# A change to a kernel

A Trainium2 kernel in raw Bass. Each change is traced through the code before it is run; then its result is given, and at the end why.

## The inputs

From the reference program:

~~~python
D_MODEL = 1024
BATCH = 1
SEQ = 256
DEPTH = 2
N_A_LAYERS = DEPTH // 2
N_B_LAYERS = DEPTH - N_A_LAYERS
EPS = 1e-6
NEG_INF = -1e30
GDN_QK_HEADS = 8
GDN_V_HEADS = 16
GDN_HEAD_DIM = 128
GDN_QK_DIM = GDN_QK_HEADS * GDN_HEAD_DIM
GDN_V_DIM = GDN_V_HEADS * GDN_HEAD_DIM
GDN_CONV_DIM = 2 * GDN_QK_DIM + GDN_V_DIM
GDN_IN_DIM = GDN_CONV_DIM + GDN_V_DIM + 2 * GDN_V_HEADS
GDN_CONV_WIDTH = 4
GDN_CHUNK = 64
SWA_Q_HEADS = 16
SWA_KV_HEADS = 4
SWA_GROUP = SWA_Q_HEADS // SWA_KV_HEADS
SWA_HEAD_DIM = 64
SWA_WINDOW = 128
SWA_BLOCK = 128
REL_BUCKETS = 32
REL_MAX_DISTANCE = 128
D_FF = 2816
FFN_CONV_WIDTH = 3
DEPTH_2 = 1
CHUNK = 64
Q_BLOCK = 128
GLA_HEADS = 4
GLA_DK = 128
GLA_DV = 256
GLA_LOWRANK = 16
GLA_GATE_TEMP = 16.0
MLA_HEADS = 8
MLA_Q_LORA = 384
MLA_KV_LORA = 256
MLA_NOPE = 128
MLA_ROPE = 64
MLA_V = 128
ROPE_THETA = 10000.0
D_FF_2 = ((8 * D_MODEL // 3 + 255) // 256) * 256
NORM_EPS = 1e-6
D_IN = sum(IN_SPLITS)
GLA_WIDTH = GLA_HEADS * GLA_DV
def setup_inputs(seed=0):
    out = dict(first_inputs(seed))
    for name, value in second_inputs(seed + 1).items():
        if name != "x":
            out[name + "_2"] = value
    return out
def setup_inputs(seed=0):
    import zlib
    import numpy as np
    out = dict(_drawn_inputs(seed))
    spreads = {}
    factors = {'kv_norm_w': 6.245,
     'b_norm_w': 8.0,
     'b_sinks': 15.092,
     'gla_norm_2': 27.816,
     'q_norm_2': 8.0,
     'kv_norm_2': 8.0,
     'b_gate_2': 8.0,
     'post_mix_norm_2': 3.307,
     'pre_ffn_norm_2': 3.408,
     'post_ffn_norm_2': 49.477,
     'b_a2_2': 3.87}
    for name, (base, spread) in spreads.items():
        noise = np.random.default_rng([zlib.crc32(name.encode()), seed]).standard_normal(out[name].shape)
        drawn = base * np.exp(spread * noise) if base else spread * noise
        out[name] = jnp.asarray(drawn.astype(out[name].dtype))
    for name, factor in factors.items():
        out[name] = (out[name] * factor).astype(out[name].dtype)
    return out
~~~

## The kernel

This version passes the check below. Parts that the changes do not touch are left out, as marked.

~~~python
from contextlib import ExitStack
import numpy as np
import concourse.bass as bass
from concourse import mybir
F32 = mybir.dt.float32
F32R = mybir.dt.float32r
I32 = mybir.dt.int32
ALU = mybir.AluOpType
ACT = mybir.ActivationFunctionType
AX = mybir.AxisListType
P = 128
SEQ, NT = 256, 2
D, KD = 1024, 8
UNIT = 1024
RING = 6
EPS = 1e-6
BIG = 1e30
VH = 16
QKH = 8
HD = 128
# ... lines 21 to 23 left out
GH, GDV = 4, 256
MH = 8
QL, KVL = 384, 256
# ... lines 27 to 31 left out
BASE, _n = {}, 0
for _name, _count in PLAN:
    BASE[_name] = _n
    _n += _count
UNITS = _n
COLS = [("a_norm", 8), ("ffn0_norm", 8), ("kv_norm", 8), ("b_norm", 8), ("ffn1_norm", 8),
# ... lines 38 to 40 left out
COL, _n = {}, 0
for _name, _count in COLS:
    COL[_name] = _n
    _n += _count
NCOLS = _n
# ... lines 46 to 52 left out
class Named(dict):
    def __getattr__(self, name):
        return self[name]
def unit(k, i=0):
    return Named(u=k + RING * i, q=k // RING + i, s=k % RING,
                           first=isinstance(i, int) and k + RING * i < RING)
def build(nc, x, stream, cols, tabs, rows, w_a2, rel_table, positions, out, band_scratch):
    with ExitStack() as ctx:
        def sb(name, shape, dt=F32):
            return ctx.enter_context(nc.sbuf_tensor(name, shape, dt))
        def sem(name):
            return ctx.enter_context(nc.semaphore(name))
        def sems(stage, names):
            return Named(**{n: sem(f"{stage}_{n}") for n in names.split()})
        raw = sb("raw", [P, RING, UNIT])
        whi = sb("whi", [P, RING, UNIT], F32R)
        wlo = sb("wlo", [P, RING, UNIT], F32R)
        xhi = sb("xhi", [P, 16, SEQ], F32R)
        xlo = sb("xlo", [P, 16, SEQ], F32R)
        fhi = sb("fhi", [P, 2, SEQ], F32R)
        flo = sb("flo", [P, 2, SEQ], F32R)
        resid = sb("resid", [P, NT, D])
        scr = sb("scr", [P, NT, D])
        col = sb("col", [P, NCOLS])
        tab = sb("tab", [P, NTABS])
# ... lines 78 to 84 stand in the diff
            n = int(np.prod(shape))
            assert offset + n <= AREA, (offset, n)
            v = area[:, offset:offset + n]
            if len(shape) == 2:
                v = v.rearrange("p (a b) -> p a b", a=shape[0])
            if len(shape) == 3:
                v = v.rearrange("p (a b c) -> p a b c", a=shape[0], b=shape[1])
            return v, offset + n
        ps = [ctx.enter_context(nc.psum_tensor(f"bank{b}", [P, 512], F32)) for b in range(8)]
        def tabv(name):
            n = dict(TABS)[name]
            return tab[:, TAB[name]:TAB[name] + n]
# ... lines 97 to 99 left out
        ident, ones, tri = tabv("ident"), tabv("ones"), tabv("tri")
        landed = [sem(f"landed{s}") for s in range(RING)]
        hi_ready, lo_ready, unit_done = sem("hi_ready"), sem("lo_ready"), sem("unit_done")
# ... lines 103 to 121 left out
        def three(out_ap, a_hi, a_lo, b_hi, b_lo, start, stop):
# ... lines 123 to 149 stand in the diff
            def link(ins):
                n[0] += 1
                ins.then_inc(s, 1)
                eng.wait_ge(s, n[0])
            return link
# ... lines 155 to 167 stand in the diff
                 "gla": [("gla_norm", 0)], "mla": [(None, 8)], "mixed": [(None, 0)],
                 "ffn2": [("pre_ffn", 0)]}
        TR = sems("turn", "ready turned hi lo")
# ... lines 171 to 189 stand in the diff
                for name, slot in TURNS[key]:
# ... lines 191 to 193 left out
        def turn_dve(dve, key):
            for pair in range(4):
                n = len(TURNS[key])
                dve.wait_ge(TR.hi, TB[key].split + 2 * n * (pair + 1))
                for name, slot in TURNS[key]:
                    for k in (2 * pair, 2 * pair + 1):
                        dve.scalar_tensor_tensor(
                            xlo[:, slot + k, :], ps[4 + pair][:, k % 2 * SEQ:k % 2 * SEQ + SEQ],
                            weight_of(name, k), xhi[:, slot + k, :].bitcast(F32), ALU.mult,
                            ALU.subtract).then_inc(TR.lo, 1)
# ... lines 204 to 231 stand in the diff
        ffn_a, _o = carve(_o, 2, SEQ)
        ACC = [[ps[0][:], ps[1][:]], [ps[2][:], ps[3][:]]]
        def ffn_unit(f, j, i, what):
            b = BASE[f"ffn{f}"]
            if what == "down":
                return unit(b + 3 * j + 4 if j < NF - 1 else b + 3 * NF - 1, i)
            half = 0 if what == "gate" else 1
            return unit(b + half if j == 0 else b + 3 * j - 1 + half, i)
        def ffn_pe(pe, f, conv):
            s = FS[f]
            bank_free, per_tile = (s.conv, 2) if conv else (s.act, 1)
            def up(j, i, reused):
# ... lines 244 to 256 stand in the diff
            with pe.Fori(0, (NF - 2) // 2) as i:
# ... lines 258 to 337 left out
        CV = sems("qkv", "first tap conv silu square turned copied_v copied_k")
        GT = sems("gate", "copied ba exp absx logs g beta cum cum_copied")
        QK, _o = carve(0, 16, SEQ)
        V, _o = carve(_o, NT, VH * HD)
        _groups = _o
        cy, _o = carve(_groups, 2, SEQ)
        csq, _o = carve(_o, P)
        cvt, _o = carve(_o, 2, SEQ)
        cba, _o = carve(_o, SEQ)
        bufs = []
        _o = _groups
        for m in range(2):
            bufs.append([])
            for t in range(NT):
# ... lines 352 to 357 left out
# ... lines 358 to 367 stand in the diff
            refill(act, BASE["ba"])
            act.wait_ge(GT.ba, 1)
# ... lines 370 to 378 left out
        def gates_dve(dve):
# ... lines 380 to 389 left out
            dve.scalar_tensor_tensor(gs(G), gs(G), -1.0,
# ... lines 391 to 398 stand in the diff
            mm.then_inc(GT.ba, 1)
            for b in range(32 + 2):
# ... lines 401 to 410 left out
# ... lines 411 to 425 stand in the diff
                act.wait_ge(CV.conv, b + 1)
# ... lines 427 to 433 left out
            def sum_squares(b):
                act.wait_ge(CV.turned, b + 1)
                for t in range(NT):
# ... lines 437 to 443 stand in the diff
                if b >= 2:
                    act.wait_ge(CV.silu, b - 1)
# ... lines 446 to 453 left out
        def qkv_dve(dve):
# ... lines 455 to 461 stand in the diff
                for tap in (1, 2, 3):
                    ins = dve.scalar_tensor_tensor(y[:, tap:SEQ], src[:, 0:SEQ - tap],
# ... lines 464 to 468 left out
                if b == 9:
                    dve.wait_ge(GT.cum, 1)
                    dve_link(dve.tensor_copy(gsc[:, GC * 32:GC * 32 + 32], ps[7][:, 0:32]))
                    dve.tensor_tensor(gsc[:, DEC * 32:DEC * 32 + 32], ps[7][:, 32:64],
                                      gsc[:, GC * 32:GC * 32 + 32], ALU.subtract).then_inc(GT.cum_copied, 1)
# ... lines 474 to 485 stand in the diff
        def by_head(i, t, g):
            c = i * 32 + t * 16 + 4 * g
            return gsc[:, c:c + 4].unsqueeze(2).broadcast_to([P, 4, P])
        def scalar(i, t, h):
            c = i * 32 + t * 16 + h
            return gsc[:, c:c + 1]
        def heads(bank, n=P):
# ... lines 493 to 495 left out
        def flat(buf):
            return buf.rearrange("p h c -> p (h c)")
        def group_cols(x, t, g):
            return x[:, t, g * 512:g * 512 + 512].rearrange("p (h c) -> p h c", h=4)
        def slot_of(k):
            return (k + 8) % 16
        def delta_pe(pe):
# ... lines 503 to 508 left out
            for p in range(2):
                if p:
                    pe.wait_ge(DN.o, 4 * p)
                for m, t in BOTH:
                    g, tok = 2 * p + m, slice(t * P, t * P + P)
                    for kq in range(2):
                        k, q = QK[:, 2 * g + kq, tok], QK[:, 8 + 2 * g + kq, tok]
# ... lines 516 to 523 stand in the diff
                        b = bufs[m][t]
                        if lv == 0:
                            pe.wait_ge(DN.init, 4 * p + i + 1)
# ... lines 527 to 536 left out
                    for i, (m, t) in enumerate(BOTH):
# ... lines 538 to 543 left out
                        mm.then_inc(DN.tpm, 1)
                for i in range(4):
                    pe.wait_ge(DN.updated, (p * LEVELS + LEVELS - 1) * 4 + i + 1)
# ... lines 547 to 555 stand in the diff
                    g = 2 * p + m
                    pe.wait_ge(DN.vn1, g + 1)
# ... lines 558 to 620 left out
        def delta_act(act):
# ... lines 622 to 631 stand in the diff
                for n in range(4 * LEVELS):
                    m, t = BOTH[n % 4]
                    act.wait_ge(DN.flipped, 4 * LEVELS * p + n + 1)
# ... lines 635 to 648 left out
            def split(pair):
                if pair == 4:
                    act.wait_ge(unit_done, BASE["wout"])
                act.wait_ge(DN.turned, pair + 1)
                s = slot_of(2 * pair)
                act.activation(xhi[:, s:s + 2, :].rearrange("p a b -> p (a b)"),
                               ps[4 + pair % 4][:], ACT.Copy, scale=colv("out_norm")).then_inc(DN.hi, 1)
# ... lines 656 to 673 left out
        def delta_dve(dve):
            dve.wait_ge(IN.tabs, 16)
            for m, t in BOTH:
# ... lines 677 to 683 stand in the diff
                return gs(i).rearrange("p t (h r) -> p t h r", r=2)
            def shared(i, q=0):
                return gs(i)[:, :, 8 * q:8 * q + 8].unsqueeze(3).broadcast_to([P, NT, 8, 2])
# ... lines 687 to 707 stand in the diff
                    for h in range(4):
                        hh, c = 4 * g + h, h // 2 * 256
# ... lines 710 to 714 left out
                for lv in range(LEVELS):
# ... lines 716 to 724 left out
                    for i, (m, t) in enumerate(BOTH):
# ... lines 726 to 729 left out
                        else:
                            product = flat(b.Pm)
# ... lines 732 to 741 stand in the diff
                    dve_link(dve.tensor_tensor(b0.Pm, heads(XB_[m][0]), by_head(BRK, 0, g), ALU.mult))
                    dve.tensor_tensor(b0.T, b0.Pm, by_head(RKDEC, 0, g), ALU.mult).then_inc(DN.vn1, 1)
                for m, (b0, b1) in enumerate(bufs):
# ... lines 745 to 751 stand in the diff
                    g = 2 * p + m
                    dve.wait_ge(DN.o1p, g + 1)
# ... lines 754 to 759 left out
                for m, (b0, b1) in enumerate(bufs):
                    g = 2 * p + m
                    dve.wait_ge(DN.o2p, g + 1)
# ... lines 763 to 769 stand in the diff
                    dve.tensor_tensor(v, v, by_head(ORS, t, c), ALU.mult).then_inc(DN.normed, 1)
            def split(pair):
                dve.wait_ge(DN.hi, pair + 1)
                s = slot_of(2 * pair)
                dve.scalar_tensor_tensor(xlo[:, s:s + 2, :].rearrange("p a b -> p (a b)"),
                                         ps[4 + pair % 4][:], colv("out_norm"),
                                         xhi[:, s:s + 2, :].rearrange("p a b -> p (a b)").bitcast(F32),
                                         ALU.mult, ALU.subtract).then_inc(DN.lo, 1)
# ... lines 778 to 790 left out
        AT = sems("attn", "scores maxed exps turned copied outs sunk total inverse")
# ... lines 792 to 801 left out
        PARTS = (slice(0, P), slice(P, 384))
        att_stat = sb("att_stat", [P, 4 * 32])
        def att(i, n):
            return att_stat[:, i * 32:i * 32 + 2 * n].rearrange("p (h t) -> p h t", t=NT)
# ... lines 806 to 856 left out
        def attention_finish(dve, a, extra):
            n, b = a.heads, a.base
            dve.wait_ge(AT.exps, b + n)
# ... lines 860 to 873 stand in the diff
            skewed = bass.AP(tensor=band_scratch.tensor, offset=band_scratch.offset + P - 1,
                             ap=[[BANDX, P], [P * 384, AH], [1, SEQ]])
            act.dma_start(bias_, skewed).then_inc(SW.bias, 16)
# ... lines 877 to 888 stand in the diff
                weights_still(pe, unit(BASE["wq"] + b), [ps[(2 + b) % 4][:, 0:SEQ]], KD, 8)
# ... lines 890 to 903 left out
            def copy(last, dst, bank, scale=1.0):
                act.wait_ge(unit_done, last + 1)
                act.activation(dst, ps[bank][:, 0:SEQ], ACT.Copy, scale=scale).then_inc(SW.copied, 1)
# ... lines 907 to 930 left out
        def swa_dve(dve):
# ... lines 932 to 940 left out
            turn_dve(dve, "attn")
# ... lines 942 to 948 stand in the diff
        LA, _s1 = carve(_o, NT, 512)
        ST, _o = carve(_o, 2, GH * GDV)
        GG, _o = carve(_o, NT, D)
# ... lines 952 to 962 left out
        row_post, _t = carve(14336, D)
        row_ffn, _t = carve(_t, D)
# ... lines 965 to 979 stand in the diff
                tokens_still(pe, unit(BASE["ckv"] + k), [[ps[2 + t][:, 0:KVL]] for t in range(NT)],
# ... lines 981 to 1047 left out
            for i in range(2):
# ... lines 1049 to 1055 stand in the diff
            for i in range(2):
# ... lines 1057 to 1073 left out
            pe.wait_ge(MX.ya_used, 4)
            attention_pe(pe, mla, scores, lambda h, t: VM[:, t, h * P:h * P + P])
# ... lines 1076 to 1082 stand in the diff
                tokens_still(pe, unit(BASE["w2"] + k), ACC, [k], 512, xhi, xlo, k == 0, k == KD - 1)
            turn_pe(pe, "ffn2", scr)
            ffn_pe(pe, 2, False)
        def block2_act(act):
            def copy(last, dst, bank, func=ACT.Copy, scale=1.0, done=MX.copied):
                act.wait_ge(unit_done, last + 1)
# ... lines 1089 to 1096 stand in the diff
            for name, n, dst, b0, width in (("cq", 4, CQ, 0, QL), ("ckv", 2, CKV, 2, KVL)):
# ... lines 1098 to 1176 left out
                refill(act, BASE["omla"] + k)
# ... lines 1178 to 1192 stand in the diff
# ... lines 1193 to 1200 left out
            dve.scalar_tensor_tensor(LA, LA, 0.0, LT, ALU.min, ALU.subtract).then_inc(MX.la, 1)
# ... lines 1202 to 1208 stand in the diff
            dve.wait_ge(MX.decays, 1)
# ... lines 1210 to 1226 left out
            for c in range(2 * NT):
# ... lines 1228 to 1232 left out
                for h in range(GH):
# ... lines 1234 to 1236 left out
                    if c == 0:
                        ins = dve.tensor_copy(new, kv)
                    else:
# ... lines 1240 to 1255 stand in the diff
            part = scr[:, 0, :].rearrange("p (a b) -> p a b", a=4)
# ... lines 1257 to 1274 left out
            attention_finish(dve, mla, lambda: None)
# ... lines 1276 to 1295 stand in the diff
        ang, _o = carve(0, SEQ)
# ... lines 1297 to 1320 left out
        def start_dve(dve):
            dve.memset(rel[32:33, :], -BIG).then_inc(IN.scaled, 1)
            dve_link(dve.memset(band[0:16, :], 0.0))
            dve.wait_ge(IN.band_ps, 1)
# ... lines 1325 to 1333 stand in the diff
            c1, c2 = 6.28125, float(np.float32(int((2 * np.pi - 6.28125) * 2 ** 20) / 2 ** 20))
# ... lines 1335 to 1349 left out
        def _(sp):
# ... lines 1351 to 1355 left out
                    load_unit(sp, unit(k, i))
# ... lines 1357 to 1363 stand in the diff
        def _(pool):
# ... lines 1365 to 1371 left out
        @block.scalar
# ... lines 1373 to 1379 stand in the diff
# ... lines 1380 to 1385 left out
# ... lines 1386 to 1398 stand in the diff
        @block.tensor
        def _(pe):
# ... lines 1401 to 1445 left out
    for lv in range(LEVELS):
# ... lines 1447 to 1469 left out
    order = [g[0], v[0], g[1], v[1], d[0]]
# ... lines 1471 to 1479 left out
    w2 = f["w_in_2"][0]
# ... lines 1481 to 1525 left out
    cols = np.concatenate([c[name].astype(np.float32) for name, _ in COLS], 1)
# ... lines 1527 to 1547 left out
~~~

## The check

Each version is built for the chip and then run in the instruction-level simulator with its race detector on. The run must end, and the outputs must be finite and agree with the reference within bounds. A version can fail by a data race, a semaphore race, a deadlock, NaN or inf, wrong values, a read of memory that it has not written, or a refusal by the build. The simulator fills memory that was never written with NaN and refuses most reads of bytes that still belong to an earlier tile.

## Change 1, to the kernel above

~~~diff
--- before.py
+++ after.py
@@ -78,7 +78,7 @@
         cosT = sb("cosT", [P, SEQ])
         sinT = sb("sinT", [P, SEQ])
         small = sb("small", [P, 48])
-        stat = sb("stat", [P, 64])
+        stat = sb("stat", [P, 72])
         AREA = 19100
         area = sb("area", [P, AREA])
         def carve(offset, *shape):
@@ -123,27 +123,31 @@
             nc.tensor.matmul(out_ap, a_hi, b_hi, start=start, stop=False)
             nc.tensor.matmul(out_ap, a_hi, b_lo, start=False, stop=False)
             return nc.tensor.matmul(out_ap, a_lo, b_hi, start=False, stop=stop)
-        def weights_still(pe, n, outs, kts, xs):
+        def weights_still(pe, n, outs, kts, xs, split=None):
             pe.wait_ge(lo_ready, n.u + 1)
             i = 0
             for o in outs:
                 for k in range(kts):
+                    if split:
+                        pe.wait_ge(TR.lo, split(k))
                     w = slice(i * P, i * P + P)
                     mm = three(o, whi[:, n.s, w], wlo[:, n.s, w], xhi[:, xs + k, :], xlo[:, xs + k, :],
                                k == 0, k == kts - 1)
                     i += 1
             mm.then_inc(unit_done, 1)
-        def tokens_still(pe, n, banks, slots, width, ah, al, first, last):
+        def tokens_still(pe, n, banks, slots, width, ah, al, first, last, halves_first=False):
             pe.wait_ge(lo_ready, n.u + 1)
             halves = len(banks[0])
-            for t in range(NT):
+            order = [(t, h) for t in range(NT) for h in range(halves)]
+            if halves_first:
+                order = [(t, h) for h in range(halves) for t in range(NT)]
+            for t, h in order:
                 tok = slice(t * P, t * P + P)
-                for h in range(halves):
-                    for i, k in enumerate(slots):
-                        w0 = (i * halves + h) * width
-                        w = slice(w0, w0 + width)
-                        mm = three(banks[t][h], ah[:, k, tok], al[:, k, tok], whi[:, n.s, w],
-                                   wlo[:, n.s, w], first and i == 0, last and i == len(slots) - 1)
+                for i, k in enumerate(slots):
+                    w0 = (i * halves + h) * width
+                    w = slice(w0, w0 + width)
+                    mm = three(banks[t][h], ah[:, k, tok], al[:, k, tok], whi[:, n.s, w],
+                               wlo[:, n.s, w], first and i == 0, last and i == len(slots) - 1)
             mm.then_inc(unit_done, 1)
         def chain(eng, name):
             s, n = sem(name), [0]
@@ -155,13 +159,21 @@
         dve_link = chain(nc.vector, "dve_chain")
         act_link = chain(nc.scalar, "act_chain")
         root_tmp = sb("root_tmp", [P, 32])
-        def inverse_root(dve, y, w, eps, tmp):
-            dve_link(dve.tensor_scalar(w, w, eps, None, ALU.add))
+        def inverse_root(dve, y, w, n, eps, tmp):
+            dve_link(dve.tensor_scalar(w, w, 1.0 / n, eps, ALU.mult, ALU.add))
             dve_link(dve.tensor_scalar(tmp.bitcast(I32), w.bitcast(I32), 1, None, ALU.logical_shift_right))
             dve_link(dve.tensor_scalar(y.bitcast(I32), tmp.bitcast(I32), -1.0, float(0x5F3759DF), ALU.mult, ALU.add))
             for _ in range(3):
                 dve_link(dve.tensor_tensor(tmp, y, w, ALU.mult))
                 dve_link(dve.scalar_tensor_tensor(tmp, tmp, -0.5, y, ALU.mult, ALU.mult))
+                dve_link(dve.scalar_tensor_tensor(y, tmp, 1.5, y, ALU.add, ALU.mult))
+        def inverse_root_of_one(dve, y, w, n, eps, tmp):
+            dve_link(dve.tensor_scalar(w, w, -0.5 / n, -0.5 * eps, ALU.mult, ALU.add))
+            dve_link(dve.tensor_scalar(tmp.bitcast(I32), w.bitcast(I32), 1, None, ALU.logical_shift_right))
+            dve_link(dve.tensor_scalar(y.bitcast(I32), tmp.bitcast(I32), -1.0,
+                                       float(0x5F3759DF - 0x400000 + 0x40000000), ALU.mult, ALU.add))
+            for _ in range(3):
+                dve_link(dve.scalar_tensor_tensor(tmp, w, y, y, ALU.mult, ALU.mult))
                 dve_link(dve.scalar_tensor_tensor(y, tmp, 1.5, y, ALU.add, ALU.mult))
         TURNS = {"a": [("a_norm", 0)], "ffn0": [("ffn0_norm", 0)], "b": [("kv_norm", 0), ("b_norm", 8)],
                  "attn": [(None, 0)], "ffn1": [("ffn1_norm", 0)], "mix": [("pre_mix", 0)],
@@ -171,19 +183,27 @@
         TB, _i, _c = {}, 0, 0
         for _k, _v in TURNS.items():
             _c += 8 * len(_v)
-            TB[_k] = Named(ready=2 * _i, turned=4 * _i, split=_c - 8 * len(_v), done=_c)
+            TB[_k] = Named(ready=4 * _i, halves_first=_k in ("attn", "gla", "mla", "mixed"), turned=4 * _i, split=_c - 8 * len(_v), done=_c)
             _i += 1
         def weight_of(name, k):
             return 1.0 if name is None else colv(name, k % 2 if name == "gla_norm" else k)
         def turn_pe(pe, key, src):
-            for pair in range(4):
-                for t in range(NT):
-                    if pair == 0:
-                        pe.wait_ge(TR.ready, TB[key].ready + t + 1)
-                    for k in (2 * pair, 2 * pair + 1):
-                        c = k % 2 * SEQ + t * P
-                        mm = pe.transpose(ps[4 + pair][:, c:c + P], src[:, t, k * P:k * P + P], ident)
-                mm.then_inc(TR.turned, 1)
+            b = TB[key]
+            order = [(t, pair) for t in range(NT) for pair in range(4)]
+            if b.halves_first:
+                order = [(t, pair) for pair in range(4) for t in range(NT)]
+            for t, pair in order:
+                half = pair // 2
+                if pair % 2 == 0:
+                    pe.wait_ge(TR.ready, b.ready + 1 + (2 * half + t if b.halves_first else 2 * t + half))
+                for k in (2 * pair, 2 * pair + 1):
+                    c = k % 2 * SEQ + t * P
+                    mm = pe.transpose(ps[4 + pair][:, c:c + P], src[:, t, k * P:k * P + P], ident)
+                if t == NT - 1:
+                    mm.then_inc(TR.turned, 1)
+        def split_of(key, copy=0):
+            n = len(TURNS[key])
+            return lambda k: TB[key].split + 2 * n * (k // 2) + 2 * copy + k % 2 + 1
         def turn_act(act, key):
             for pair in range(4):
                 act.wait_ge(TR.turned, TB[key].turned + pair + 1)
@@ -204,28 +224,31 @@
         NORMS = {k: i for i, k in enumerate(["a", "ffn0", "b", "ffn1", "final", "mix", "post_mix",
                                              "ffn2", "post_ffn"])}
         squares, rescaled = sem("squares"), sem("rescaled")
-        def norm_act(act, key, ready, value, src=resid):
-            st = 4 * NORMS[key]
+        HALVES = [(t, h, slice(h * 512, h * 512 + 512)) for t in range(NT) for h in range(2)]
+        def norm_act(act, key, ready, value, src=None):
+            for i, (t, h, cols) in enumerate(HALVES):
+                st = 8 * NORMS[key] + i
+                act.wait_ge(ready, value(t, h))
+                act.activation(scr[:, t, cols], src[t][h] if src else resid[:, t, cols], ACT.Square,
+                               accum_out=stat[:, st:st + 1]).then_inc(squares, 1)
+        def norm_dve(dve, key, row=None, src=None):
+            n, base = NORMS[key], 8 * NORMS[key]
             for t in range(NT):
-                act.wait_ge(ready, value(t))
-                act.activation(scr[:, t, :], src[:, t, :], ACT.Square,
-                               accum_out=stat[:, st + t:st + t + 1]).then_inc(squares, 1)
-        def norm_dve(dve, key, row=None, src=resid):
-            i, st = NORMS[key], 4 * NORMS[key]
-            dve.wait_ge(squares, NT * (i + 1))
-            inverse_root(dve, stat[:, st + 2:st + 4], stat[:, st:st + 2], D * EPS, root_tmp[:, 0:2])
-            for t in range(NT):
-                r = stat[:, st + 2 + t:st + 3 + t]
-                ins = dve.tensor_scalar(scr[:, t, :], src[:, t, :], r, float(D) ** 0.5, ALU.mult, ALU.mult)
-                if row is None:
-                    ins.then_inc(TR.ready, 1)
-                elif key == "final":
-                    dve_link(ins)
-                    dve.tensor_tensor(resid[:, t, :], scr[:, t, :], row, ALU.mult).then_inc(rescaled, 1)
-                else:
-                    dve_link(ins)
-                    dve_link(dve.tensor_tensor(scr[:, t, :], scr[:, t, :], row, ALU.mult))
-                    dve.tensor_tensor(resid[:, t, :], resid[:, t, :], scr[:, t, :], ALU.add).then_inc(rescaled, 1)
+                a, b, r = (stat[:, base + i:base + i + 1] for i in (2 * t, 2 * t + 1, 4 + 2 * t))
+                tmp = stat[:, base + 5 + 2 * t:base + 6 + 2 * t]
+                dve.wait_ge(squares, 4 * n + 2 * t + 2)
+                dve_link(dve.tensor_tensor(a, a, b, ALU.add))
+                inverse_root_of_one(dve, r, a, D, EPS, tmp)
+                for h in range(2):
+                    cols = slice(h * 512, h * 512 + 512)
+                    x, y = resid[:, t, cols], scr[:, t, cols]
+                    if row is None:
+                        dve.tensor_scalar(y, x, r, None, ALU.mult).then_inc(TR.ready, 1)
+                    elif src is None:
+                        dve.scalar_tensor_tensor(x, x, r, row[:, cols], ALU.mult, ALU.mult).then_inc(rescaled, 1)
+                    else:
+                        dve_link(dve.scalar_tensor_tensor(y, src[t][h], r, row[:, cols], ALU.mult, ALU.mult))
+                        dve.tensor_tensor(x, x, y, ALU.add).then_inc(rescaled, 1)
         FS = {f: sems(f"ffn{f}", "first tap conv silu act hi lo resid") for f in range(3)}
         ffn_g, _o = carve(AREA - 6 * SEQ, 2, SEQ)
         ffn_v, _o = carve(_o, 2, SEQ)
@@ -244,13 +267,13 @@
                 for half, what in enumerate(("gate", "val")):
                     if reused:
                         pe.wait_ge(bank_free, per_tile * (j - 2) + 2 * per_tile * i + (half + 1 if conv else 1))
-                    weights_still(pe, ffn_unit(f, j, i, what), [ps[4 + j % 2 * 2 + half][:, 0:SEQ]], KD, 0)
+                    weights_still(pe, ffn_unit(f, j, i, what), [ps[4 + j % 2 * 2 + half][:, 0:SEQ]], KD, 0,
+                                  None if reused or j or half else split_of(f"ffn{f}"))
             def down(j, i, first=False, last=False):
                 pe.wait_ge(s.lo, j + 2 * i + 1)
                 p = j % 2
                 tokens_still(pe, ffn_unit(f, j, i, "down"), ACC, [0], 512, fhi[:, p:p + 1, :],
                              flo[:, p:p + 1, :], first, last)
-            pe.wait_ge(TR.lo, TB[f"ffn{f}"].done)
             up(0, 0, False)
             up(1, 0, False)
             down(0, 0, first=True)
@@ -358,10 +381,10 @@
                 bufs[m].append(b_)
         K1, _o = carve(_o, QKH, P)
         Z = carve(_groups, 2, NT * 512)[0]
-        gsc = sb("gsc", [P, 17 * 32])
+        gsc = sb("gsc", [P, 18 * 32])
         def gs(i, heads=16):
             return gsc[:, i * 32:i * 32 + 32].rearrange("p (t h) -> p t h", t=NT)
-        BETA, G, GC, EGC, NEGC, DEC, RK, NK, BRK, RK2B, RKDEC, ROQ, SSQ, TMP, TMP2, OSS, ORS = range(17)
+        BETA, G, GC, EGC, NEGC, DEC, RK, NK, BRK, RK2B, RKDEC, ROQ, SSQ, TMP, TMP2, OSS, ORS, NGC = range(18)
         def gates_act(act):
             act.wait_ge(unit_done, BASE["ba"] + 1)
             act.activation(cba[0:32, :], ps[0][0:32, 0:SEQ], ACT.Copy).then_inc(GT.copied, 1)
@@ -391,8 +414,7 @@
                                      small[:, 16:32].unsqueeze(1).broadcast_to([P, NT, 16]), ALU.mult,
                                      ALU.mult).then_inc(GT.g, 1)
         def qkv_pe(pe):
-            pe.wait_ge(TR.lo, TB["a"].done)
-            weights_still(pe, unit(BASE["ba"]), [ps[0][:, 0:SEQ]], KD, 0)
+            weights_still(pe, unit(BASE["ba"]), [ps[0][:, 0:SEQ]], KD, 0, split_of("a"))
             pe.wait_ge(GT.copied, 1)
             for t in range(NT):
                 mm = pe.transpose(ps[7][:, t * 32:t * 32 + 32], cba[0:32, t * P:t * P + P], ident[0:32, 0:32])
@@ -411,15 +433,15 @@
                 c = b - 2
                 if c >= 0:
                     pe.wait_ge(CV.silu, c + 1)
-                    if 2 <= c < 10:
-                        pe.wait_ge(CV.copied_k, c - 1)
-                    elif c >= 18:
-                        pe.wait_ge(CV.copied_v, c - 17)
-                    elif c >= 2:
-                        pe.wait_ge(CV.square, 2 * c - 2)
+                    if 3 <= c < 11:
+                        pe.wait_ge(CV.copied_k, c - 2)
+                    elif c >= 19:
+                        pe.wait_ge(CV.copied_v, c - 18)
+                    elif c >= 3:
+                        pe.wait_ge(CV.square, 2 * c - 4)
                     for t in range(NT):
                         src = QK[:, c, t * P:t * P + P] if c < 16 else cvt[:, c % 2, t * P:t * P + P]
-                        mm = pe.transpose(ps[5 + c % 2][:, t * P:t * P + P], src, ident)
+                        mm = pe.transpose(ps[4 + c % 3][:, t * P:t * P + P], src, ident)
                     mm.then_inc(CV.turned, 1)
         def qkv_act(act):
             def finish(b):
@@ -437,7 +459,7 @@
                     if b or t:
                         act.wait_ge(CV.square, 2 * b + t)
                     c = SSQ * 32 + t * 16 + b
-                    act.activation(csq, ps[5 + b % 2][:, t * P:t * P + P], ACT.Square,
+                    act.activation(csq, ps[4 + b % 3][:, t * P:t * P + P], ACT.Square,
                                    accum_out=gsc[:, c:c + 1]).then_inc(CV.square, 1)
             for b in range(32):
                 act.wait_ge(unit_done, BASE["qkv"] + b + 1)
@@ -455,7 +477,7 @@
             def copy_v(b):
                 dve.wait_ge(CV.turned, b + 1)
                 dve.tensor_copy(V[:, :, (b - 16) * P:(b - 15) * P],
-                                ps[5 + b % 2][:, 0:SEQ].rearrange("p (t c) -> p t c", t=NT)).then_inc(CV.copied_v, 1)
+                                ps[4 + b % 3][:, 0:SEQ].rearrange("p (t c) -> p t c", t=NT)).then_inc(CV.copied_v, 1)
             for b in range(32):
                 src, y = ps[(b + 1) % 4], cy[:, b % 2, :]
                 dve.wait_ge(CV.first, b + 1)
@@ -474,12 +496,12 @@
                 if 4 <= b < 12:
                     h = b - 4
                     dve.wait_ge(CV.square, 2 * h + 2)
-                    dve.tensor_copy(K1[:, h, :], ps[5 + h % 2][:, 0:P]).then_inc(CV.copied_k, 1)
+                    dve.tensor_copy(K1[:, h, :], ps[4 + h % 3][:, 0:P]).then_inc(CV.copied_k, 1)
                 if b >= 19:
                     copy_v(b - 3)
             for b in (29, 30, 31):
                 copy_v(b)
-        DN = sems("delta", "setup diff decay mat init prod masked tpm updated flipped tt r1 vn1p vn1 o1p s1p s1 kqs r2 "
+        DN = sems("delta", "setup decay mat init prod masked tpm updated flipped tt r1 vn1p vn1 o1p s1p s1 kqs r2 "
                   "vn2p vn2 o2p o squares normed cleared gated z_silu turned hi lo resid exps")
         XB_, YB_ = ((ps[0], ps[2]), (ps[4], ps[6])), ((ps[1], ps[3]), (ps[5], ps[7]))
         BOTH = [(m, t) for m in range(2) for t in range(NT)]
@@ -516,8 +538,9 @@
                         pe.matmul(XB_[m][t][:, kq * 256:kq * 256 + P], k, k, start=True, stop=True)
                         pe.matmul(XB_[m][t][:, kq * 256 + P:kq * 256 + 256], k, q, start=True, stop=True)
                     for h in range(4):
-                        mm = pe.matmul(YB_[m][t][:, h * P:h * P + P],
-                                       scalar(G, t, 4 * g + h).broadcast_to([P, P]), tri, start=True, stop=True)
+                        pe.matmul(YB_[m][t][:, h * P:h * P + P],
+                                  scalar(G, t, 4 * g + h).broadcast_to([P, P]), tri, start=True, stop=False)
+                        mm = pe.matmul(YB_[m][t][:, h * P:h * P + P], ident, tabv("future"), start=False, stop=True)
                     mm.then_inc(DN.setup, 1)
                 for lv in range(LEVELS):
                     for i, (m, t) in enumerate(BOTH):
@@ -547,9 +570,10 @@
                     flip(p, LEVELS - 1, i)
                 pe.wait_ge(DN.tt, 4 * LEVELS * (p + 1))
                 for m, (b0, b1) in enumerate(bufs):
-                    pe.wait_ge(DN.r1, 2 * p + m + 1)
+                    pe.wait_ge(DN.r1, 4 * p + 2 * m + 1)
                     for h in range(4):
-                        mm = pe.matmul(XB_[m][0][:, h * P:h * P + P], b0.TT[:, h, :], b0.M[:, h, :],
+                        mm = pe.matmul(XB_[m][0][:, h * P:h * P + P], b0.TT[:, h, :],
+                                       V[:, 0, (2 * p + m) * 512 + h * P:(2 * p + m) * 512 + h * P + P],
                                        start=True, stop=True)
                     mm.then_inc(DN.vn1p, 1)
                 for m, (b0, b1) in enumerate(bufs):
@@ -622,10 +646,17 @@
             act.wait_ge(GT.cum_copied, 1)
             act.activation(gsc[:, EGC * 32:EGC * 32 + 32], gsc[:, GC * 32:GC * 32 + 32], ACT.Exp).then_inc(DN.exps, 1)
             act.activation(gsc[:, DEC * 32:DEC * 32 + 32], gsc[:, DEC * 32:DEC * 32 + 32], ACT.Exp).then_inc(DN.exps, 1)
+            act.wait_ge(DN.exps, 3)
             for p in range(2):
                 for i, (m, t) in enumerate(BOTH):
-                    act.wait_ge(DN.diff, 4 * p + i + 1)
-                    act.activation(flat(bufs[m][t].T), flat(bufs[m][t].T), ACT.Exp).then_inc(DN.decay, 1)
+                    act.wait_ge(DN.setup, 4 * p + i + 1)
+                    if p:
+                        act.wait_ge(DN.o, 4)
+                    for h in range(4):
+                        hh = 8 * p + 4 * m + h
+                        ins = act.activation(bufs[m][t].T[:, h, :], YB_[m][t][:, h * P:h * P + P], ACT.Exp,
+                                             bias=scalar(NGC, t, hh))
+                    ins.then_inc(DN.decay, 1)
                 for i, (m, t) in enumerate(BOTH):
                     act.wait_ge(DN.mat, 4 * p + i + 1)
                     act.activation(bufs[m][t].T, ident.unsqueeze(1).broadcast_to([P, 4, P]), ACT.Copy).then_inc(DN.init, 1)
@@ -677,7 +708,7 @@
                 dve.memset(bufs[m][t].Pm, 0.0).then_inc(DN.cleared, 1)
             w, rk, nk = (gsc[:, i * 32:i * 32 + 32] for i in (SSQ, RK, NK))
             dve.wait_ge(CV.square, 32)
-            inverse_root(dve, rk, w, EPS, root_tmp[:])
+            inverse_root(dve, rk, w, 1, EPS, root_tmp[:])
             dve_link(dve.tensor_tensor(nk, w, rk, ALU.mult))
             dve.wait_ge(DN.exps, 2)
             def pairs(i):
@@ -687,21 +718,12 @@
             dve_link(dve.tensor_tensor(pairs(BRK), pairs(BETA), shared(RK), ALU.mult))
             dve_link(dve.tensor_tensor(pairs(RK2B), pairs(BRK), shared(RK), ALU.mult))
             dve_link(dve.tensor_tensor(pairs(RKDEC), pairs(DEC), shared(RK), ALU.mult))
+            dve.tensor_scalar(gs(NGC), gs(GC), -1.0, None, ALU.mult).then_inc(DN.exps, 1)
             dve_link(dve.tensor_scalar(gs(NEGC), gs(EGC), -1.0, None, ALU.mult))
             dve_link(dve.tensor_copy(pairs(TMP), shared(NK)))
             dve_link(dve.tensor_copy(pairs(ROQ), shared(RK, 1)))
             dve_link(dve.tensor_scalar(gs(ROQ), gs(ROQ), float(HD) ** -0.5, None, ALU.mult))
             for p in range(2):
-                for i, (m, t) in enumerate(BOTH):
-                    g, b = 2 * p + m, bufs[m][t]
-                    dve.wait_ge(DN.setup, 4 * p + i + 1)
-                    if p:
-                        dve.wait_ge(DN.o, 4)
-                    for h in range(4):
-                        ins = dve.scalar_tensor_tensor(b.T[:, h, :], YB_[m][t][:, h * P:h * P + P],
-                                                       scalar(GC, t, 4 * g + h), tabv("future"),
-                                                       ALU.subtract, ALU.min)
-                    ins.then_inc(DN.diff, 1)
                 for i, (m, t) in enumerate(BOTH):
                     g, b = 2 * p + m, bufs[m][t]
                     dve.wait_ge(DN.decay, 4 * p + i + 1)
@@ -732,10 +754,10 @@
                             dve.wait_ge(DN.masked, p * LEVELS * 4 + i + 1)
                         left = blocks(flat(b.T), s, 0)
                         dve.tensor_tensor(left, left, blocks(product, s, 0), ALU.subtract).then_inc(DN.updated, 1)
-                for m, (b0, b1) in enumerate(bufs):
-                    g = 2 * p + m
-                    dve.tensor_tensor(b0.M, group_cols(V, 0, g), by_head(TMP, 0, g), ALU.mult).then_inc(DN.r1, 1)
-                    dve_link(dve.tensor_tensor(b1.M, group_cols(V, 1, g), by_head(TMP, 1, g), ALU.mult))
+                    if 1 <= lv <= 4:
+                        m, t = BOTH[lv - 1]
+                        v = group_cols(V, t, 2 * p + m)
+                        dve.tensor_tensor(v, v, by_head(TMP, t, 2 * p + m), ALU.mult).then_inc(DN.r1, 1)
                 for m, (b0, b1) in enumerate(bufs):
                     g = 2 * p + m
                     dve.wait_ge(DN.vn1p, g + 1)
@@ -745,7 +767,8 @@
                     g = 2 * p + m
                     dve.wait_ge(DN.kqs, g + 1)
                     dve_link(dve.tensor_tensor(b1.Pm, heads(XB_[m][1]), by_head(NEGC, 1, g), ALU.mult))
-                    dve.tensor_tensor(b1.M, b1.M, b1.Pm, ALU.add).then_inc(DN.r2, 1)
+                    dve.wait_ge(DN.r1, 4 * p + 4)
+                    dve.tensor_tensor(b1.M, group_cols(V, 1, g), b1.Pm, ALU.add).then_inc(DN.r2, 1)
                     dve.wait_ge(DN.r2, g + 1)
                     dve_link(dve.tensor_tensor(b1.Pm, heads(YB_[m][1]), by_head(EGC, 1, g), ALU.mult))
                 for m in range(2):
@@ -763,7 +786,7 @@
                     dve_link(dve.tensor_tensor(b1.Pm, heads(XB_[m][1]), b1.Pm, ALU.add))
                     dve.tensor_tensor(group_cols(V, 1, g), b1.Pm, by_head(ROQ, 1, g), ALU.mult).then_inc(DN.o, 1)
             dve.wait_ge(DN.squares, 32)
-            inverse_root(dve, gsc[:, ORS * 32:ORS * 32 + 32], gsc[:, OSS * 32:OSS * 32 + 32], HD * EPS, root_tmp[:])
+            inverse_root(dve, gsc[:, ORS * 32:ORS * 32 + 32], gsc[:, OSS * 32:OSS * 32 + 32], HD, EPS, root_tmp[:])
             for c in range(4):
                 for t in range(NT):
                     v = group_cols(V, t, c)
@@ -860,14 +883,14 @@
             extra()
             dve_link(dve.reciprocal(att(3, n), att(1, n)))
             dve.wait_ge(AT.outs, b + n)
-            for t in range(NT):
-                for half in range(2):
-                    hs = n // 2
-                    ins = dve.tensor_tensor(
+            hs = n // 2
+            for half in range(2):
+                for t in range(NT):
+                    dve.tensor_tensor(
                         a.AO[:, t, half * 512:half * 512 + 512].rearrange("p (h c) -> p h c", h=hs),
                         ACC[t][half].rearrange("p (h c) -> p h c", h=hs),
-                        att(3, n)[:, half * hs:half * hs + hs, t:t + 1].broadcast_to([P, hs, a.width]), ALU.mult)
-                ins.then_inc(TR.ready, 1)
+                        att(3, n)[:, half * hs:half * hs + hs, t:t + 1].broadcast_to([P, hs, a.width]),
+                        ALU.mult).then_inc(TR.ready, 1)
         SW = sems("swa", "bias row_final row_b cleared copied resid")
         def swa_load(act):
             act.wait_ge(IN.band_out, 16)
@@ -877,12 +900,12 @@
             act.dma_start(row_final, rows["final"].broadcast_to([P, D])).then_inc(SW.row_final, 16)
             act.dma_start(row_b_a2, rows["b_a2"].broadcast_to([P, 512])).then_inc(SW.row_b, 16)
         def swa_pe(pe):
-            pe.wait_ge(TR.lo, TB["b"].done)
             for b in range(2):
-                weights_still(pe, unit(BASE["kv"] + b), [ps[b][:, 0:SEQ]], KD, 0)
+                weights_still(pe, unit(BASE["kv"] + b), [ps[b][:, 0:SEQ]], KD, 0, None if b else split_of("b"))
             for k in range(2):
                 tokens_still(pe, unit(BASE["kv"] + 2 + k), [[ps[4][:, 0:SEQ]], [ps[5][:, 0:SEQ]]],
                              [4 * k + i for i in range(4)], SEQ, xhi, xlo, k == 0, k == 1)
+            pe.wait_ge(TR.lo, TB["b"].done)
             for b in range(8):
                 if b >= 2:
                     pe.wait_ge(SW.copied, b + 1 if b >= 4 else b - 1)
@@ -942,7 +965,7 @@
             add_residual(dve, BASE["wo"] + KD - 1, SW.resid)
         MX = sems("mix", "w_a2 row_gate row_post row_ffn copied la_made la_x la_ln la suffix decays kdec "
                   "c_squares c_ready c_turned c_hi c_lo gates_in sigmoid kv state o o_squares up_copied "
-                  "rope_made roped ya_used w2_copied")
+                  "rope_made roped ya_used")
         GV, _o = carve(0, NT, D)
         GK, _o = carve(_o, NT, 512)
         GQT, _o = carve(_o, GH, SEQ)
@@ -965,15 +988,14 @@
         QP, _t = carve(16384, 4, SEQ)
         W_A2, _t = carve(17408, 512)
         KP, _t = carve(17920, SEQ)
-        MIXED = carve(0, NT, D)[0]
         mla = Named(heads=MH, width=P, share=1, base=AH, S=swa.S, PT=swa.PT, AO=carve(6144, NT, D)[0])
         DC = att_stat[:, 0:16]
         OSQ, CSQ = att_stat[:, 32:48], att_stat[:, 64:72]
         CHUNKS = ("gk0", "gv0", "gv1", "gg0", "gg1", "gates0", "gates1", "gates2", "gates3")
         def block2_pe(pe):
             turn_pe(pe, "mix", scr)
-            pe.wait_ge(TR.lo, TB["mix"].done)
             for k in range(4):
+                pe.wait_ge(TR.lo, split_of("mix")(2 * k + 1))
                 tokens_still(pe, unit(BASE["cq"] + k), [[ps[t][:, 0:QL]] for t in range(NT)], [2 * k, 2 * k + 1],
                              QL, xhi, xlo, k == 0, k == 3)
             for k in range(2):
@@ -1049,7 +1071,7 @@
                 pe.wait_ge(MX.up_copied, 4 + 2 * i)
                 banks = (ps[6], ps[7]) if i == 0 else (ps[4], ps[5])
                 weights_still(pe, unit(BASE["kn"] + i), [b[:, c:c + SEQ] for b in banks for c in (0, SEQ)], 2, 11)
-            pe.wait_ge(TR.ready, TB["gla"].ready + 2)
+            pe.wait_ge(TR.ready, TB["gla"].ready + 4)
             for i in range(2):
                 tokens_still(pe, unit(BASE["vm"] + i), ACC, [11 + i], 512, xhi, xlo, i == 0, i == 1)
             pe.wait_ge(MX.up_copied, 10)
@@ -1076,7 +1098,8 @@
             turn_pe(pe, "mla", mla.AO)
             for k in range(KD):
                 pe.wait_ge(TR.lo, TB["mla"].split + k + 1)
-                tokens_still(pe, unit(BASE["omla"] + k), ACC, [8 + k], 512, xhi, xlo, k == 0, k == KD - 1)
+                tokens_still(pe, unit(BASE["omla"] + k), ACC, [8 + k], 512, xhi, xlo, k == 0, k == KD - 1,
+                             halves_first=True)
             turn_pe(pe, "mixed", GA)
             for k in range(KD):
                 pe.wait_ge(TR.lo, TB["mixed"].split + k + 1)
@@ -1089,8 +1112,8 @@
                 act.activation(dst, bank, func, scale=scale).then_inc(done, 1)
             act.wait_ge(FS[1].resid, 1)
             act.dma_start(W_A2[0:16, :], w_a2).then_inc(MX.w_a2, 16)
-            norm_act(act, "final", FS[1].resid, lambda t: 2 * t + 2)
-            norm_act(act, "mix", rescaled, lambda t: t + 1)
+            norm_act(act, "final", FS[1].resid, lambda t, h: 2 * t + h + 1)
+            norm_act(act, "mix", rescaled, lambda t, h: 2 * t + h + 1)
             turn_act(act, "mix")
             act.dma_start(scr[:].rearrange("p t c -> p (t c)"),
                           rows["b_gate"].broadcast_to([P, 2 * D])).then_inc(MX.row_gate, 16)
@@ -1178,15 +1201,11 @@
             turn_act(act, "mixed")
             for k in range(KD):
                 refill(act, BASE["w2"] + k)
-            for i in range(4):
-                copy(BASE["w2"] + 7, MIXED[:, i // 2, i % 2 * 512:i % 2 * 512 + 512], ACC[i // 2][i % 2], done=MX.w2_copied)
-            norm_act(act, "post_mix", MX.w2_copied, lambda t: 2 * t + 2, MIXED)
-            norm_act(act, "ffn2", rescaled, lambda t: t + 3)
+            norm_act(act, "post_mix", unit_done, lambda t, h: BASE["ffn2"], ACC)
+            norm_act(act, "ffn2", rescaled, lambda t, h: 5 + 2 * t + h)
             turn_act(act, "ffn2")
             ffn_act(act, 2, False)
-            for i in range(4):
-                copy(UNITS - 1, MIXED[:, i // 2, i % 2 * 512:i % 2 * 512 + 512], ACC[i // 2][i % 2], done=MX.w2_copied)
-            norm_act(act, "post_ffn", MX.w2_copied, lambda t: 2 * t + 6, MIXED)
+            norm_act(act, "post_ffn", unit_done, lambda t, h: UNITS, ACC)
         def block2_dve(dve):
             dve.wait_ge(SW.row_final, 16)
             norm_dve(dve, "final", row_final)
@@ -1202,7 +1221,7 @@
             dve.wait_ge(MX.c_squares, 4)
             for i, (src, width) in enumerate(((CQ, QL), (CKV, KVL))):
                 ss, r = CSQ[:, 2 * i:2 * i + 2], CSQ[:, 4 + 2 * i:6 + 2 * i]
-                inverse_root(dve, r, ss, width * EPS, root_tmp[:, 0:2])
+                inverse_root(dve, r, ss, width, EPS, root_tmp[:, 0:2])
                 for t in range(NT):
                     ins = dve.tensor_scalar(src[:, t, :], src[:, t, :], r[:, t:t + 1], None, ALU.mult)
             ins.then_inc(MX.c_ready, 1)
@@ -1240,16 +1259,15 @@
                         ins = dve.scalar_tensor_tensor(new, old, DC[:, i:i + 1], kv, ALU.mult, ALU.add)
                 ins.then_inc(MX.state, 1)
             dve.wait_ge(MX.o_squares, 8)
-            inverse_root(dve, OSQ[:, 8:16], OSQ[:, 0:8], GDV * EPS, root_tmp[:, 0:8])
-            for t in range(NT):
-                for half in range(2):
+            inverse_root(dve, OSQ[:, 8:16], OSQ[:, 0:8], GDV, EPS, root_tmp[:, 0:8])
+            for half in range(2):
+                for t in range(NT):
                     i = 8 + t * GH + half * 2
                     o = OG[:, t, half * 512:half * 512 + 512]
                     dve_link(dve.tensor_tensor(o.rearrange("p (h c) -> p h c", h=2),
                                                ACC[t][half].rearrange("p (h c) -> p h c", h=2),
                                                OSQ[:, i:i + 2].unsqueeze(2).broadcast_to([P, 2, GDV]), ALU.mult))
-                    ins = dve.tensor_tensor(o, o, GG[:, t, half * 512:half * 512 + 512], ALU.mult)
-                ins.then_inc(TR.ready, 1)
+                    dve.tensor_tensor(o, o, GG[:, t, half * 512:half * 512 + 512], ALU.mult).then_inc(TR.ready, 1)
             dve.wait_ge(MX.rope_made, 1)
             dve.wait_ge(IN.rope, 1)
             dve.wait_ge(IN.sin, 2)
@@ -1276,20 +1294,19 @@
             turn_dve(dve, "mla")
             dve.wait_ge(unit_done, BASE["omla"] + KD)
             dve.wait_ge(MX.ya_used, 4)
-            for t in range(NT):
-                for half in range(2):
+            for half in range(2):
+                for t in range(NT):
                     a, b = (g[:, t, half * 512:half * 512 + 512] for g in (GA, GB))
                     dve_link(dve.tensor_tensor(b, b, ACC[t][half], ALU.mult))
-                    ins = dve.tensor_tensor(a, a, b, ALU.add)
-                ins.then_inc(TR.ready, 1)
+                    dve.tensor_tensor(a, a, b, ALU.add).then_inc(TR.ready, 1)
             turn_dve(dve, "mixed")
             dve.wait_ge(MX.row_post, 16)
-            norm_dve(dve, "post_mix", row_post, MIXED)
+            norm_dve(dve, "post_mix", row_post, ACC)
             norm_dve(dve, "ffn2")
             turn_dve(dve, "ffn2")
             ffn_dve(dve, 2, False)
             dve.wait_ge(MX.row_ffn, 16)
-            norm_dve(dve, "post_ffn", row_ffn, MIXED)
+            norm_dve(dve, "post_ffn", row_ffn, ACC)
         IN = sems("in", "tabs ident cols small pos rel x0 x1 band_ps band band_out sin scaled rope angle")
         rel = sb("rel", [P, 16])
         band = sb("band", [P, 384])
@@ -1325,9 +1342,6 @@
             dve.tensor_copy(band[0:16, 0:BANDX], ps[1][0:16, 0:BANDX]).then_inc(IN.band, 1)
             dve.wait_ge(IN.cols, 16)
         def start_dve_late(dve):
-            for name, n, width in (("out_norm", 1, HD), ("gla_norm", 2, GDV), ("q_norm", 3, QL), ("kv2_norm", 2, KVL)):
-                c = col[:, COL[name]:COL[name] + n]
-                dve_link(dve.tensor_scalar(c, c, float(width) ** 0.5, None, ALU.mult))
             dve.wait_ge(IN.pos, 16)
             dve_link(dve.tensor_copy(ang, posi))
             dve_link(dve.tensor_scalar(ang, ang, colv("inv_freq"), None, ALU.mult))
@@ -1357,7 +1371,7 @@
             for k in range(UNITS // RING * RING, UNITS):
                 load_unit(sp, unit(k))
             for t in range(NT):
-                sp.wait_ge(rescaled, 2 * NT + t + 1)
+                sp.wait_ge(rescaled, 4 * NT + 2 * t + 2)
                 sp.dma_start(out[t * P:t * P + P, :], resid[:, t, :]).then_inc(out_done, 16)
             sp.wait_ge(out_done, 16 * NT)
         @block.gpsimd
@@ -1373,7 +1387,7 @@
         def _(act):
             load_parameters(act)
             act.wait_ge(IN.x0, 16)
-            norm_act(act, "a", IN.x1, lambda t: 16)
+            norm_act(act, "a", IN.x1, lambda t, h: 16)
             round_unit(act, unit(0))
             round_unit(act, unit(1))
             act.wait_ge(IN.cols, 16)
@@ -1386,13 +1400,13 @@
             delta_act(act)
             act.wait_ge(DN.resid, 1)
             swa_load(act)
-            norm_act(act, "ffn0", DN.resid, lambda t: 2 * t + 2)
+            norm_act(act, "ffn0", DN.resid, lambda t, h: 2 * t + h + 1)
             turn_act(act, "ffn0")
             ffn_act(act, 0, True)
-            norm_act(act, "b", FS[0].resid, lambda t: 2 * t + 2)
+            norm_act(act, "b", FS[0].resid, lambda t, h: 2 * t + h + 1)
             turn_act(act, "b")
             swa_act(act)
-            norm_act(act, "ffn1", SW.resid, lambda t: 2 * t + 2)
+            norm_act(act, "ffn1", SW.resid, lambda t, h: 2 * t + h + 1)
             turn_act(act, "ffn1")
             ffn_act(act, 1, True)
             block2_act(act)
~~~

### Trace

1. Hunks in order.
- `stat` grows from 64 to 72 columns.
- `weights_still` gains per-k waits on `TR.lo`; `tokens_still` gains a (h, t) order.
- `inverse_root` takes n; `inverse_root_of_one` is new.
- `TB.ready` becomes 4 per turn; `turn_pe` is reordered over banks 4..7; `split_of` is new.
- `norm_act`/`norm_dve` work in half rows: `squares`, `rescaled`, `TR.ready`, `scr`, `resid`.
- `ffn_pe`: the wait on `done` goes and the first `up` gets a split. Banks 4..7.
- `gsc` gains column group NGC.
- `qkv_pe`: the ba unit gets a split (bank 0), and the transposes rotate over banks 4, 5, 6.
- Delta: the mask is added by PE, ACT takes the exp from PSUM with bias NGC, `DN.diff` goes, and V is scaled in place (`DN.r1`).
- `attention_finish`, GLA output and mixed: half-major order.
- `swa_pe`: the `done` wait moves after kv.
- `block2`: cq split, MIXED removed, squares straight from ACC.
- `start_dve_late`: the sqrt(width) factors go. The tail waits are recounted.

2. `stat`: nine keys, base 8n, last column 8*8+7 = 71, inside 72. For t=0, a, b, r and tmp are columns 0, 1, 4, 5; for t=1 they are 2, 3, 6, 7. No overlap. `squares` rises by 4 per norm, and the wait `4 * n + 2 * t + 2` is met after both halves of t. The keys run in index order in the printed engine programs.

3. Is the new root right? w becomes -m/2, with m = sum/n + eps. Its bits shifted right logically are 0x40000000 + (bits(m)>>1) - 0x400000. The constant 0x5F3759DF - 0x400000 + 0x40000000 minus that gives 0x5F3759DF - (bits(m)>>1), the usual guess. The Trainium skill (DVE scalar operands) states that logical shifts are exact on the 32-bit lane. The constant exceeds 2^31 but is an fp32 immediate, and the difference is near 0x3F800000, which fits int32. The loop computes -m/2*y*y, then (that + 1.5)*y: Newton. Scalars are [P,1]. Every step is linked. Closed.

4. Scale factors: the plain root now uses sum/n + eps, so sqrt(n) is already in the root, and both the `float(D) ** 0.5` factor and the column scaling are gone. With n = 1 for q and k nothing changes. Consistent.

5. `TR.ready`: `norm_dve` increments in (t, h) order. The non-halves order waits 1+2t+half: values 1, 2, 3, 4. The halves-first order waits 1+2*half+t, and its producers loop half outside t: 1, 2, 3, 4. `TR.turned` rises at t = 1 for pairs 0, 1, 2, 3 in order either way. The vm units overwrite ACC after `TB["gla"].ready + 4`, when all four halves have been read. Closed.

6. `rescaled`: final gives 1..4 and mix waits `2 * t + h + 1`; post_mix gives 5..8 and ffn2 waits `5 + 2 * t + h`; post_ffn gives 9..12 and SP waits 10 and 12. Correct. In post_mix DVE reads ACC[0] (banks 0, 1) after its squares while ACT squares banks 2, 3: separate banks. PLAN is left out, so that BASE["ffn2"] equals BASE["w2"]+8 cannot be read directly.

7. `split_of`: with n = 1 the value is split+k+1. For "b" with n = 2 the DVE order is name 0 k0, k1, name 1 k0, k1, so k=7 of copy 0 is split+14. `turn_dve` waits for `TR.hi` of the whole pair first, so both xhi and xlo are ready. Values read are right.

8. The split lets PE write PSUM while the turn is still being read out of banks 4..7. Which banks does each split user write?
- ba: `ps[0]`. Outside 4..7.
- kv units 0 and 1: `ps[b]`, banks 0 and 1. kv+2 writes banks 4 and 5, but only after split+14, and pairs 0 and 1 were complete at split+8. Safe.
- cq: `ps[t]`, banks 0 and 1. Safe.
- FFN: `[ps[4 + j % 2 * 2 + half][:, 0:SEQ]]` with j=0, half=0 is bank 4. This one lies inside the turn.

9. Following bank 4 for ffn0. `turn_pe` puts k=0 in `ps[4][:, 0:256]` and k=1 in `ps[4][:, 256:512]`. ACT reads both, and DVE waits for `TR.hi` at split+2, so ACT is finished there. DVE then issues k=0, which reads columns 0:256 and increments `TR.lo` to split+1, and k=1, which reads `ps[4 + pair][:, k % 2 * SEQ:...]`, columns 256:512, and increments to split+2.

10. PE in `up(0, 0, False)` gets `split_of("ffn0")`, since reused, j and half are all false. At k=0 it executes `pe.wait_ge(TR.lo, split(k))` with split+1, then `three` writes `ps[4][:, 0:SEQ]`. Nothing orders this write against DVE's k=1 read of the same bank. The next wait, split+2, precedes only the k=1 matmuls. The removed line `pe.wait_ge(TR.lo, TB[f"ffn{f}"].done)` had covered it. Could `lo_ready` delay PE? It concerns weights only and does not depend on this DVE read.

11. The bytes differ (0:256 against 256:512), so no value is overwritten. The Trainium skill on PSUM says that a TensorE write and a VectorE read in one bank × quadrant collide even at disjoint columns, and asks for guarding by bank. Both use all 128 partitions. DVE issues k=1 directly after k=0, while PE is released by k=0's increment, so the overlap is the ordinary schedule. It repeats for ffn1 and ffn2.

12. qkv rotation: c=3 waits copied_k 1 (h=0, bank 4); c=10 waits 8; c=11 waits square 18 (c=8); c=18 waits square 32 (c=15); c=19 waits copied_v 1 (block 16). Each frees bank 4+c%3. copied_k for h is made at DVE trip h+4, before PE trip h+5, so there is no cycle. Bank 7 stays with the gates.

13. Delta: NGC is written by DVE with the third `DN.exps`, after its wait for 2, and ACT waits 3. The mask matmul follows its `start=True` partner directly in the same region, so accumulation is sound. The `future` values are left out; with 0 and a large negative, sum and min agree after the exp. T in p=1 is guarded by `DN.o` 4. `DN.init` follows ACT's PSUM read, so PE reuses YB in order.

14. V in place: r1 rises at levels 1..4 for (0,0), (0,1), (1,0), (1,1). PE waits 4p+1 and 4p+3, which are the two t=0 groups, and DVE waits 4p+4 before using t=1. Closed. `gsc` and `stat` grow by 32 and 8 floats while the area is unchanged.

15. Weighing: arithmetic, counts and delta chains close on the printed lines. The one open place is bank 4 in the first FFN `up`, reached first in ffn0. Its columns are disjoint, so only a bank-level check reports it, but a PSUM bank conflict counts as a data race. The forecast is a PSUM bank conflict between PE's k=0 matmul and DVE's k=1 read.

Verdict before the run: it fails with a data race (chance of passing: 30 in 100).

### Result

The version failed with a data race.

~~~text
PsumBankConflict: PSUM bank conflict (core 0): PE WRITE(bank4) and the earlier DVE READ(bank4) both use PSUM bank 4, partitions 0-31, and nothing orders them: the earlier instruction is DVE instruction #490 and engine PE is only synchronized with DVE instructions through #489.
Prior Instruction I-8726 : DVE TensorScalarPtr out=[dt.float32r@xlo_set+256:[[4096, 128], [1, 256]]] in=[dt.float32@bank4_set+256:[[512, 128], [1, 256]], dt.float32@col_set+9:[[555, 128], [1, 1]], dt.float32@xhi_set+256:[[4096, 128], [1, 256]]] op0=AluOpType.mult reverse0=False op1=AluOpType.subtract reverse1=False apply_transpose=False is_tensor_scalar_addr=False is_scalar_tensor_tensor=True is_tensor_tensor_scan=False negate_second_output=False  update:S[turn_lo]++1
Current Instruction I-4707 :  PE Matmult wait:S[turn_lo]>=9 out=[dt.float32@bank4_set:[[512, 128], [1, 256]]] in=[dt.float32r@xhi_set:[[4096, 128], [1, 256]], dt.float32r@whi_set+5120:[[6144, 128], [1, 128]]] start_tensor_calc=True stop_tensor_calc=False tile_size=(128, 128) tile_position=(0, 0) 
~~~

## Trying a fix

Steps 8 to 11 found it. Current Instruction I-4707 is PE's k=0 Matmult on bank4, waiting `turn_lo` >=9, which is split+1 for ffn0. Prior Instruction I-8726 is DVE #490, the k=1 read at `bank4_set+256`. PE needs split+2 before its first write there, in all three FFNs.

~~~diff
--- before.py
+++ after.py
@@ -275,4 +275,5 @@
                 tokens_still(pe, ffn_unit(f, j, i, "down"), ACC, [0], 512, fhi[:, p:p + 1, :],
                              flo[:, p:p + 1, :], first, last)
+            pe.wait_ge(TR.lo, split_of(f"ffn{f}")(1))
             up(0, 0, False)
             up(1, 0, False)
~~~

`split_of` at k=1 gives split+2, so both DVE reads of bank 4 precede the k=0 matmul, and the `TR.hi` wait orders ACT's reads too. Later k keep their own waits; bank 5 is first written after split+8. DVE reaches split+2 without this matmul, so no cycle arises. The line covers ffn0, ffn1 and ffn2. The remaining risk is a later fault hidden behind the first, in left-out lines around the post_mix norm or attention; the printed counts close. Chance of passing: 85 in 100.

The patched version passed the check.

The run confirms that waiting for split+2 before `up(0, 0, False)` orders the pair in the simulator; the patched version was not run on a chip. The patch cures the fault. It gives up one overlap, the first FFN k=0 matmul beside DVE's k=1 read, and leaves FFN's own waits for k=0 and k=1 with nothing to add. The ba unit, the first kv unit and the cq units keep their split waits. The printed code shows no other place to mend.

## Why change 1 failed

The deciding rule is in the Trainium skill's PSUM page: two engines on one bank and quadrant need ordering, whatever the columns. Before the change, `pe.wait_ge(TR.lo, TB[f"ffn{f}"].done)` put the whole turn, and so every read of its banks, before the first FFN matmul.

A chip could be harmed too: the page gives a TensorE write that overlaps in time with a VectorE read of the same bank and quadrant, even at disjoint columns, as `PSUM_COLLISION`, with colliding reads mostly getting wrong data.

The trace in hindsight. The forecast was right. Steps 8 to 11 decided it, and they hold: step 8 listed the banks that each split user writes, step 9 counted DVE's two reads, step 10 found the value that releases PE, and step 11 applied the bank rule.

Step 6 left the value of BASE["ffn2"] open because PLAN is left out, and step 13 assumed the values of `future`. The patched version keeps those lines, so its simulator pass settles both for the check, along with the changed roots, the bank rotation and the in-place scaling of V. It settles nothing about a chip. The trace named no second fault, and the run showed none.

To carry over. When a wait for a whole stage is split into per-item waits, list the PSUM bank and quadrants of each write it releases, and check that every other engine's remaining read or write there, at any columns, is ordered before that write, by the value waited for or by another wait.
